# A change to a kernel

A Trainium2 kernel in Tile. Each change is traced through the code before it is run; then its result is given, and at the end why.

## The inputs

From the reference program:

~~~python
D_MODEL = 1024
BATCH = 1
SEQ = 512
DEPTH = 1
MEM_LEN = 256
HEAD_DIM = 64
N_MIXERS = 4
MIX_W = 256
Q_BLOCK = 128
NSA_HEADS = 4
NSA_KV_HEADS = 2
NSA_GROUP = NSA_HEADS // NSA_KV_HEADS
CMP_LEN = 32
CMP_STRIDE = 16
CMP_HID = 256
SEL_BLOCK = 64
SEL_TOPK = 8
WINDOW = 512
FORCE_SCORE = 1e4
SB_HEADS = 4
RNN_W = 256
RNN_BLOCKS = 4
RNN_BW = RNN_W // RNN_BLOCKS
CONV_W = 4
LRU_C = 8.0
MLA_HEADS = 4
MLA_Q_RANK = 192
MLA_KV_RANK = 128
MLA_NOPE = 64
MLA_ROPE = 32
MLA_V = 64
ROPE_THETA = 10000.0
X_HEADS = 4
X_HEAD_DIM = 128
N_GROUPS = 4
EXPERTS_PER_GROUP = 8
N_EXPERTS = N_GROUPS * EXPERTS_PER_GROUP
TOPK_IN_GROUP = 2
D_EXPERT = 512
EXPERT_CHUNK = 256
DN_ALPHA = (2.0 * DEPTH) ** 0.25
DN_BETA = (8.0 * DEPTH) ** -0.25
LN_EPS = 1e-5
RMS_EPS = 1e-6
IN_OFFSETS = tuple(int(o) for o in np.concatenate([[0], np.cumsum(IN_SPLITS)[:-1]]))
N_IN = sum(IN_SPLITS)
kernel_name = 'hybrid_nsa_sb_rglru_mla_hmoe_deepnorm'
~~~

The reference program's inputs, by name, type and shape:

~~~text
x: float32 [1, 512, 1024]
mem: float32 [1, 256, 1024]
w_in: float32 [1, 1024, 6764]
nsa_cmp_pos: float32 [1, 2, 32, 64]
nsa_cmp_w1: float32 [1, 2, 2048, 256]
nsa_cmp_w2: float32 [1, 2, 256, 64]
rnn_conv_w: float32 [1, 4, 256]
rnn_conv_b: float32 [1, 256]
rnn_ga_w: float32 [1, 4, 64, 64]
rnn_ga_b: float32 [1, 256]
rnn_gx_w: float32 [1, 4, 64, 64]
rnn_gx_b: float32 [1, 256]
rnn_lambda: float32 [1, 256]
mla_q_norm: float32 [1, 192]
mla_kv_norm: float32 [1, 128]
mla_w_uq: float32 [1, 192, 384]
mla_w_ukv: float32 [1, 128, 512]
w_branch: float32 [1, 4, 256, 1024]
w_out: float32 [1, 1024, 1024]
ln1_g: float32 [1, 1024]
ln1_b: float32 [1, 1024]
x_wq: float32 [1, 1024, 512]
x_wkv: float32 [1, 1024, 1024]
x_wo: float32 [1, 512, 1024]
ln2_g: float32 [1, 1024]
ln2_b: float32 [1, 1024]
moe_rg_w: float32 [1, 1024, 4]
moe_rg_b: float32 [1, 4]
moe_re_w: float32 [1, 1024, 32]
moe_re_b: float32 [1, 32]
moe_w_gu: float32 [1, 32, 1024, 1024]
moe_w_down: float32 [1, 32, 512, 1024]
ln3_g: float32 [1, 1024]
ln3_b: float32 [1, 1024]
~~~

## The kernel

This version passes the check below. Parts that the changes do not touch are left out, as marked.

~~~python
from contextlib import ExitStack
import numpy as np
import concourse.bass as bass
import concourse.bacc as bacc
import concourse.tile as tile
from concourse import mybir
from concourse.ap import dram_disjoint_views
from concourse.bass_utils import run_bass_kernel_spmd
F32 = mybir.dt.float32
F32R = mybir.dt.float32r
BF16 = mybir.dt.bfloat16
F16 = mybir.dt.float16
I32 = mybir.dt.int32
U32 = mybir.dt.uint32
AF = mybir.ActivationFunctionType
ALU = mybir.AluOpType
AX = mybir.AxisListType
PSUM = bass.MemoryType.PSUM
S = 512
D = 1024
NT = 4
NK = 8
E = 32
ALPHA = 2.0 ** 0.25
NEG = -1.0e30
SLOT = 64
SPAN = (0, 1), (0, 1, 2), (1, 2, 3), (2, 3)
RW = 40
IN_BUFS = 23
S_BUFS = 8
SW = 520
BR_BUFS = 4
_W = (256, 128, 128, 128, 128, 128, 128, 12, 256, 256, 256, 256, 256, 192, 128, 32, 4096)
_O = np.concatenate([[0], np.cumsum(_W)[:-1]]).astype(int)
(O_AQ, O_AKC, O_AVC, O_AKS, O_AVS, O_AKW, O_AVW, O_AG, O_BQ, O_BK, O_BV, O_CX, O_CG, O_DCQ, O_DCKV,
 O_DKR, O_MG) = [int(o) for o in _O]
N_IN = int(sum(_W))
T_KC, T_VC, T_Q0, T_Q1, T_KS, T_KW, T_MIX, T_BQ0, T_BQ1, T_BK0, T_BK1, T_CKV, T_CQ, T_X0, T_X1, T_G0, T_G1 = range(17)
def _r(a, n):
    return np.arange(a, a + n)
_TILES = [
    _r(O_AKC, 128), _r(O_AVC, 128), _r(O_AQ, 128), _r(O_AQ + 128, 128), _r(O_AKS, 128), _r(O_AKW, 128),
    np.concatenate([_r(O_DCQ + 128, 64), _r(O_DKR, 32), _r(O_AG, 12), np.full(20, N_IN)]),
    _r(O_BQ, 128), _r(O_BQ + 128, 128), _r(O_BK, 128), _r(O_BK + 128, 128),
    _r(O_DCKV, 128), _r(O_DCQ, 128),
    _r(O_CX, 128), _r(O_CX + 128, 128), _r(O_CG, 128), _r(O_CG + 128, 128),
]
_C_IDENT = 0
_C_ALIBI = 128
_C_CAUSAL = _C_ALIBI + 512
_C_SB1 = _C_CAUSAL + 512
_C_SB0 = _C_SB1 + 128
_C_END = _C_SB0 + 128
_C_CMP = _C_END
_C_ROPE = _C_CMP + 512
_C_PERM = _C_ROPE + 512
_C_ALL = _C_PERM + 128
_M_IOTA = 0
_M_IDX = 0
_M_GRP = 256
_M_SLOT = _M_GRP + 32
_M_LIM = _M_SLOT + 16
_M_END = _M_LIM + 8
_M_TRI = _M_END
_M_ALL = _M_TRI + 128
_P_CONVW = 0
_P_CONVB = 8
_P_GAB = 10
_P_GXB = 12
_P_LAM = 14
_P_QN = 16
_P_KVN = 18
_P_POS = 19
_P_W2 = 51
_P_END = _P_W2 + 256
# ... lines 76 to 110 left out
def _ktiles(w, n):
    k, c = w.shape
    return np.ascontiguousarray(w.reshape(k // 128, 128, c // n, n).transpose(2, 1, 0, 3))
def _prep(inp):
# ... lines 115 to 140 left out
    a["rw"] = np.ascontiguousarray(rw.reshape(8, 128, RW).transpose(1, 0, 2)).reshape(128, 8 * RW)
    a["gbt"] = np.concatenate([g[n][0].reshape(8, 128) for n in ("ln2_g", "ln2_b", "ln3_g", "ln3_b")]).T.copy()
    a["rb"] = np.concatenate([g["moe_rg_b"][0], np.full(4, -3.0e38, f), g["moe_re_b"][0]])[None, :]
    gu = g["moe_w_gu"][0].reshape(E, 4, 2, 128, 1024)
# ... lines 145 to 175 left out
def f32(ap):
    return ap.bitcast(F32)
class K:
    def __init__(self, tc, a, dbg=None):
        self.tc, self.nc, self.a, self.dbg = tc, tc.nc, a, dbg or {}
        self.n = 0
    def t(self, pool, shape, dt=F32, tag=None, bufs=None):
        self.n += 1
        kw = {} if bufs is None else {"bufs": bufs}
        return pool.tile(shape, dt, tag=tag, name=f"{tag}_{self.n}", **kw)
    def pool(self, st, name, bufs=1, **kw):
        return st.enter_context(self.tc.tile_pool(name=name, bufs=bufs, **kw))
    def dump(self, name, ap):
        if name in self.dbg:
            self.nc.sync.dma_start(self.dbg[name], ap)
    def raw(self, src, wp=None):
        t = self.t(wp or self.wp, [128, 1024], F32, "raw", 3)
        self.nc.sync.dma_start(t, src)
        return t
    def split(self, h, l, src):
        self.nc.scalar.activation(h, src, AF.Copy)
        self.nc.vector.tensor_tensor(l, src, f32(h), op=ALU.subtract)
    def wsplit(self, src, pool=False, r=None, wp=None):
        r = self.raw(src, wp) if r is None else r
        h = self.t(wp or self.wp, [128, 1024], F32R, "wh", 2 if wp is None else 3)
        l = self.t(wp or self.wp, [128, 1024], F32R, "wl", 2 if wp is None else 3)
        self.nc.scalar.activation(h, r, AF.Copy)
        (self.nc.gpsimd if pool else self.nc.vector).tensor_tensor(l, r, f32(h), op=ALU.subtract)
        return h, l
    def recip(self, t):
        for i in range(0, t.shape[1], 128):
            self.nc.vector.reciprocal(t[:, i:i + 128], t[:, i:i + 128])
    def mm(self, out, lhsT, rhs, start, stop):
        self.nc.tensor.matmul(out, lhsT, rhs, start=start, stop=stop, skip_group_check=True)
    def mm3(self, out, pairs, start=True, stop=True):
        n = len(pairs)
        for s in range(3):
            for i, (lh, ll, rh, rl) in enumerate(pairs):
                self.mm(out, ll if s == 2 else lh, rl if s == 1 else rh, start and s == 0 and i == 0,
                        stop and s == 2 and i == n - 1)
    def build(self):
        with ExitStack() as st:
            self.base = self.pool(st, "base")
            self.ident = self.t(self.base, [128, 128], F32, "ident")
            self.wp = self.pool(st, "wp")
            self.front()
            self.right = self.pool(st, "right", side="right")
            self.engines = {e.engine for e in (self.nc.tensor, self.nc.vector, self.nc.scalar)}
            with ExitStack() as order:
                self.mid(st, order)
                self.moe(st, order)
# ... lines 227 to 277 left out
    def cc(self, o, n):
        return self.cst[:, o - 128:o - 128 + n]
    def pp(self, o, n=1):
        return self.prm[:, o:o + n]
# ... lines 282 to 286 left out
        def weight(i, half):
            r, h, l = [z[:, 512 * half:512 * half + 512] for z in w[i]]
            nc.sync.dma_start(r, a["winf"][(T_KC, T_VC)[i]][:, 512 * half:512 * half + 512])
            nc.scalar.activation(h, r, AF.Copy)
            (nc.gpsimd if i else nc.vector).tensor_tensor(l, r, f32(h), op=ALU.subtract)
        def column(k):
            r = self.t(self.ip, [128, 512], F32, "in", IN_BUFS)
            nc.sync.dma_start(r, a["xT"][k])
            self.split(self.XH[:, k, :], self.XL[:, k, :], r)
# ... lines 296 to 306 left out
    def first_proj(self, w):
        ps = [self.t(self.ps, [128, 512], F32, "mm", 3) for _ in range(2)]
        for i in range(2):
            for k in range(NK):
                _, h, l = [z[:, 128 * k:128 * k + 128] for z in w[i]]
                for s, (x, y) in enumerate(((h, self.XH), (h, self.XL), (l, self.XH))):
                    self.mm(ps[i], x, y[:, k, :], k == 0 and s == 0, k == NK - 1 and s == 2)
        return ps
    def proj(self, t, r=None):
        h, l = self.wsplit(self.a["winf"][t], r=r)
        ps = self.t(self.ps, [128, 512], F32, "mm", 3)
        self.mm3(ps, [(h[:, 128 * k:128 * k + 128], l[:, 128 * k:128 * k + 128], self.XH[:, k, :], self.XL[:, k, :])
                      for k in range(NK)])
        return ps
    def copy_out(self, ps, tag=None, bufs=None):
        t = self.t(self.ip, [128, 512], F32, tag, bufs) if tag else self.t(self.fp, [128, SW], F32, "S", S_BUFS)[:, :512]
        self.nc.scalar.activation(t, ps, AF.Copy)
        return t
    def stack_q(self, ps, scales=(1.0, 1.0)):
        nc = self.nc
        out = []
        for i in range(2):
            own, oth = slice(64 * i, 64 * i + 64), slice(64 - 64 * i, 128 - 64 * i)
            s = self.t(self.ip, [128, 512], F32R, "in", IN_BUFS)
            nc.scalar.activation(s[own], ps[own], AF.Copy, scale=scales[i])
            nc.vector.scalar_tensor_tensor(s[oth], ps[own], scales[i], f32(s[own]), op0=ALU.mult, op1=ALU.subtract)
            out.append(s)
        return out
# ... lines 335 to 347 left out
    def nsa_gates(self):
        nc = self.nc
        p = self.t(self.ps, [128, 512], F32, "t", 2)
        for q in range(NT):
            nc.tensor.transpose(p[:, 128 * q:128 * q + 128], self.tmix[:, 128 * q:128 * q + 128], self.ident)
        g = self.t(self.cp, [128, 4, 12], F32, "g12")
        nc.scalar.activation(g, p.rearrange("p (q c) -> p q c", c=128)[:, :, 96:108], AF.Tanh, scale=0.5)
        nc.vector.tensor_scalar(g, g, 0.5, 0.5, op0=ALU.mult, op1=ALU.add)
        self.g12 = g
    def values(self):
        acc = [self.t(self.ps, [128, 512], F32, "mm", 3) for _ in range(3)] + [self.t(self.ps, [128, 512], F32, "o", 1)]
# ... lines 359 to 369 left out
    def gelu2(self, x, n):
        nc = self.nc
        s = self.stile()[:, :n]
        nc.scalar.activation(s, x, AF.Square)
        nc.vector.tensor_scalar(s, s, 0.044715, 1.0, op0=ALU.mult, op1=ALU.add)
        nc.vector.tensor_tensor(s, s, x, op=ALU.mult)
        nc.scalar.activation(s, s, AF.Tanh, scale=float(np.sqrt(2.0 / np.pi)))
        nc.vector.scalar_tensor_tensor(s, s, 1.0, x, op0=ALU.add, op1=ALU.mult)
        return s
    def stile(self):
        return self.t(self.fp, [128, SW], F32, "S", S_BUFS)
# ... lines 381 to 383 left out
        for i, src in enumerate(srcs):
# ... lines 385 to 404 left out
    def compress_hidden(self, c):
        ph = self.chid
        r = [[], []]
        for j in range(2):
            for i in range(2):
                t = self.t(self.ip, [128, 512], F32, "in", IN_BUFS)
                self.nc.sync.dma_start(t, self.a["w1"][2 * c + i][:, 512 * j:512 * j + 512])
                r[i].append(t)
        for j in range(4):
            for i in range(2):
                self.mm(ph[64 * i:64 * i + 64, 0:256], self.cw[i][c // 2][:, 4 * (c % 2) + j].rearrange("p g c -> p (g c)"),
                        r[i][j // 2][:, 256 * (j % 2):256 * (j % 2) + 256], c == 0 and j == 0, c == 3 and j == 3)
# ... lines 417 to 423 left out
        pt = self.t(self.ps, [128, 512], F32, "t", 2)
        for k in range(2):
            nc.tensor.transpose(pt[:, 128 * k:128 * k + 128], hid[:, 128 * k:128 * k + 128], self.ident)
        hT = self.stile()[:, :256].rearrange("p (k c) -> p k c", c=128)
# ... lines 428 to 469 left out
        pt = self.t(self.ps, [128, 512], F32, "t", 2)
# ... lines 471 to 495 left out
        tiles = []
# ... lines 497 to 513 left out
    def score64(self, qs, kh, kl):
        def f(q):
            n = max(256, 128 * (q + 1))
            ps = self.t(self.ps, [128, 512], F32, "s", 2)
            for i, k in enumerate((kh, kl)):
                self.mm(ps[:, :n], qs[:, 128 * q:128 * q + 128], k[:, :n], i == 0, i == 1)
            return ps
        return f
    def pv_pair(self, o, pairs, value, start, stop):
        for n, kt in enumerate((2, 3, 1, 0)):
            for i in (1, 0):
                self.mm(o[64 * i:64 * i + 64, 128 * kt:512], value(i, kt), pairs[i][kt][1], start and n == 0, stop and n == NT - 1)
    def branch(self, o):
        h = self.t(self.fp, [128, 512], F32R, "brh", BR_BUFS)
        l = self.t(self.fp, [128, 512], F32R, "brl", BR_BUFS)
        self.split(h, l, o)
        return h, l
# ... lines 531 to 543 left out
    def sb_proj(self):
        qs = self.stack_q(self.proj(T_BQ0)) + self.stack_q(self.proj(T_BQ1))
        ks = self.stack_k(self.proj(T_BK0)) + self.stack_k(self.proj(T_BK1))
        return qs, ks
# ... lines 548 to 581 left out
        nc, fp, ip, ps = self.nc, self.fp, self.ip, self.ps
# ... lines 583 to 669 left out
                def score(q, qh=qh, ql=ql, kh=khs[h], kl=kls[h]):
                    n = max(256, 128 * (q + 1))
                    sp = self.t(ps, [128, 512], F32, "s", 2)
                    tk = slice(128 * q, 128 * q + 128)
                    self.mm3(sp[:, :n], [(qh[0:96, tk], ql[0:96, tk], kh[0:96, :n], kl[0:96, :n])])
                    return sp
# ... lines 676 to 759 left out
    def merge(self, n, br, mix):
        nc, fp = self.nc, self.fp
        for c in range(2):
            uh = ul = None
            for d4 in range(4):
# ... lines 765 to 767 left out
                self.mm3(ps, [(h[:, 128 * k:128 * k + 128], l[:, 128 * k:128 * k + 128], self.XH[:, k, :], self.XL[:, k, :])
                              for k in range(NK)])
                g = self.t(fp, [128, 512], F32, "gate", 4)
                nc.scalar.activation(g, ps, AF.Tanh, scale=0.5)
# ... lines 772 to 785 left out
    def mixed(self, mix):
        nc = self.nc
        self.XH = self.t(self.base, [128, 8, 512], F32R, "XH")
        self.XL = self.t(self.base, [128, 8, 512], F32R, "XL")
        for d in range(8):
            nc.scalar.activation(self.XH[:, d, :], mix[d], AF.Copy, scale=0.5)
            nc.vector.scalar_tensor_tensor(self.XL[:, d, :], mix[d], 0.5, f32(self.XH[:, d, :]), op0=ALU.mult, op1=ALU.subtract)
    def load_ln(self, pool, name, tag=None, bufs=None, queue=None):
        src = self.a[name]
        out = []
        for i in range(2):
            t = self.t(pool, [128, 1024], F32, tag[i] if tag else f"ln{i}", bufs)
            (queue or self.nc.gpsimd).dma_start(t, bass.AP(tensor=src.tensor, offset=src.offset + 1024 * i, ap=[[0, 128], [1, 1024]]))
            out.append(t)
        return out
    def residual(self, stat, q, ch, p, scale):
        z = self.xt[q][:, 512 * ch:512 * ch + 512]
        self.nc.vector.scalar_tensor_tensor(z, z, scale, p, op0=ALU.mult, op1=ALU.add, accum_out=stat[:, ch:ch + 1])
    def norm_whole(self, z, stat, scr):
        nc = self.nc
        c = lambda i: stat[:, i:i + 1]
        nc.vector.tensor_scalar(c(2), c(0), c(1), -1.0 / D, op0=ALU.add, op1=ALU.mult)
        nc.scalar.activation(scr, z, AF.Square, bias=c(2), accum_out=c(3))
        nc.vector.tensor_scalar(c(4), c(3), 1.0 / D, 1e-5, op0=ALU.mult, op1=ALU.add)
        nc.gpsimd.tensor_tensor(c(5), c(4), self.mhalf, op=ALU.pow)
    def norm_square(self, stat, q, ch, scr):
        c = lambda i: stat[:, i:i + 1]
        if ch == 0:
            self.nc.vector.tensor_scalar(c(8), c(0), -2.0 / D ** 1.5, None, op0=ALU.mult)
        cs = slice(512 * ch, 512 * ch + 512)
        self.nc.scalar.activation(scr, self.xt[q][:, cs], AF.Square, scale=D ** -0.5, bias=c(8), accum_out=c(3 + ch))
    def norm_stats(self, stat):
        nc = self.nc
        c = lambda i: stat[:, i:i + 1]
        nc.vector.tensor_tensor(c(9), c(1), c(0), op=ALU.subtract)
        nc.vector.tensor_scalar(c(2), c(0), c(1), -1.0 / D, op0=ALU.add, op1=ALU.mult)
        nc.vector.tensor_scalar(c(7), c(9), -1.0 / D ** 2, None, op0=ALU.mult)
        nc.vector.tensor_scalar(c(7), c(9), c(7), 1e-5, op0=ALU.mult, op1=ALU.add)
    def norm_rstd(self, stat):
        nc = self.nc
        c = lambda i: stat[:, i:i + 1]
        nc.vector.scalar_tensor_tensor(c(3), c(3), c(7), c(4), op0=ALU.add, op1=ALU.add)
        nc.gpsimd.tensor_tensor(c(5), c(3), self.mhalf, op=ALU.pow)
        nc.gpsimd.tensor_tensor(c(6), c(2), c(5), op=ALU.mult)
    def norm_apply(self, z, stat, gb):
        nc = self.nc
        c = lambda i: stat[:, i:i + 1]
        for h in range(2):
            cs = slice(512 * h, 512 * h + 512)
            nc.vector.scalar_tensor_tensor(z[:, cs], z[:, cs], c(2), gb[0][:, cs], op0=ALU.add, op1=ALU.mult)
            nc.vector.scalar_tensor_tensor(z[:, cs], z[:, cs], c(5), gb[1][:, cs], op0=ALU.mult, op1=ALU.add)
    def gains(self, ps, ch, src=None):
        src = self.gba if src is None else src
        out = []
        for i in range(2):
            p = self.t(ps, [128, 512], F32, "s", 2)
            for k in range(4):
                r = NK * i + 4 * ch + k
                self.mm(p[:, 128 * k:128 * k + 128], src[:, r:r + 1].to_broadcast([128, 128]), self.ident, True, True)
            out.append(p)
        return out
    def rejoin(self, qs):
        for q in qs:
            self.xt[q] = self.t(self.right, [128, 1024], F32, f"xt{q}", 1)
            self.nc.gpsimd.indirect_dma_start(out=self.xt[q], out_offset=None, in_=self.zd[:, :],
                                              in_offset=bass.IndirectOffsetOnAxis(ap=self.idx[:, q:q + 1], axis=0))
    def respread(self, qs):
        if qs[0] == 0:
            self.XH, self.XL = [[self.t(self.wp, [128, 1024], F32R, tag, 2) for _ in range(2)] for tag in ("wh", "wl")]
        elif qs[0] == 2:
            base = self.t(self.base, [128, 4, 1024], F32R, "XH")
            self.XH += [base[:, 0, :], base[:, 2, :]]
            self.XL += [base[:, 1, :], base[:, 3, :]]
        for q in qs:
            self.nc.scalar.activation(self.XH[q], self.xt[q], AF.Copy)
            self.nc.vector.tensor_tensor(self.XL[q], self.xt[q], f32(self.XH[q]), op=ALU.subtract)
    def regain(self, ch, gb, qs):
        for q in qs:
            z = self.xt[q][:, 512 * ch:512 * ch + 512]
            self.nc.vector.tensor_tensor(z, z, gb[0], op=ALU.mult)
            self.nc.vector.tensor_tensor(z, z, gb[1], op=ALU.add)
    def mid(self, outer, order):
        nc, a = self.nc, self.a
        self.xt = []
        for q in range(NT):
            t = self.t(self.right, [128, 1024], F32, f"xt{q}")
# ... lines 872 to 880 left out
        with ExitStack() as st:
# ... lines 882 to 891 left out
            XH, XL = self.XH, self.XL
            with ExitStack() as sw:
                pre = self.pool(sw, "pre", side="right")
                def product(acc, w, kk, q):
                    tk, (h, l) = slice(128 * q, 128 * q + 128), w
                    self.mm3(acc, [(XH[:, 2 * kk + i, tk], XL[:, 2 * kk + i, tk], h[:, 512 * i:512 * i + 512],
                                    l[:, 512 * i:512 * i + 512]) for i in range(2)], start=kk == 0, stop=kk == 3)
                def chunk(j):
                    return self.wsplit(a["wout"][j], wp=pre if 3 <= j < 7 else None)
                acc = [self.t(ps, [128, 512], F32, "acc", 4) for _ in range(NT)]
                for kk in range(4):
                    w = chunk(kk)
                    for q in range(NT):
                        product(acc[q], w, kk, q)
                for q in range(NT):
                    self.residual(stat[q], q, 0, acc[q], ALPHA)
                w = [chunk(4 + kk) for kk in range(4)]
                for q in range(NT):
                    acc = self.t(ps, [128, 512], F32, "acc", 4)
                    for kk in range(4):
                        product(acc, w[kk], kk, q)
                    self.residual(stat[q], q, 1, acc, ALPHA)
            self.ringA = self.pool(outer, "ringA", side="right", reuse_waits="tile")
            for c in range(2):
# ... lines 916 to 921 left out
            for f in range(4):
                h, l = self.wsplit(a["wk"][f], pool=True)
                p = self.t(ps, [128, 512], F32, "s", 2)
                self.mm3(p[:, :256], [(h[:, 128 * k:128 * k + 128], l[:, 128 * k:128 * k + 128], mh[k], ml[k])
                                      for k in range(NK)])
                self.split(kh[:, f, :], kl[:, f, :], p[:, :256])
            qhl = [self.t(mp, [128, 512], F32R, t, 3) for t in ("qh", "ql")]
# ... lines 929 to 940 left out
            TH = self.t(self.base, [128, 8, 512], F32R, "XH")
            TL = self.t(self.base, [128, 8, 512], F32R, "XL")
# ... lines 943 to 960 left out
            nc.gpsimd.dma_start(rb[:, 1], bass.AP(tensor=a["rb"].tensor, offset=a["rb"].offset, ap=[[0, 128], [1, RW]]))
            gbt = self.gbt = self.t(self.right, [128, 32], F32, "gbt")
            nc.gpsimd.dma_start(gbt, a["gbt"])
            self.route_init(mq, self.t(mq, [128, 128], F32, "ones"))
            self.router_weights(pt0, mq, ps, rw, rb, gbt)
            oh, ol, oh3, ol3 = [self.t(mw, [128, 4, n], F32R, t) for n, t in ((384, "oh"), (384, "ol"), (128, "oh3"), (128, "ol3"))]
            scale = 128.0 ** -0.5
# ... lines 968 to 970 left out
            def run(g):
                for _ in g:
                    pass
            qs = []
            def project(f):
                h, l = ws[f]
                p = self.t(ps, [128, 512], F32, "acc", 4)
                for s in range(3):
                    for k in range(NK):
                        self.mm(p, (l if s == 2 else h)[:, 128 * k:128 * k + 128], (TL if s == 1 else TH)[:, k, :],
                                s == 0 and k == 0, s == 2 and k == NK - 1)
                        if s == 1 and k == 3:
                            yield
                qh, ql = [self.t(mp, [128, 512], F32R, t, 3) for t in ("qh", "ql")] if f else qhl
                self.split(qh, ql, p)
                qs.append((qh, ql))
            probs = {}
            raws = {}
            def score(f):
                products(f)
                soften(f)
# ... lines 992 to 1005 left out
            def soften(f):
                sm, sps = raws[f]
                tiles = []
                for b in range(2):
                    pt = self.t(mp, [128, 2, 256], F32, "P", 4) if f + b else p0
                    for i in range(2):
                        j = 2 * b + i
                        nc.scalar.activation(pt[:, i, :], sps[b][:, i, :], AF.Exp, bias=sm[:, 1, j:j + 1], scale=scale,
                                             accum_out=sm[:, 2, j:j + 1])
                    tiles.append(pt)
                for b in range(2):
                    cs = slice(2 * b, 2 * b + 2)
# ... lines 1018 to 1035 left out
            def attend(f):
                po = self.t(ps, [128, 512], F32, "acc", 4)
                for m in range(2):
                    self.mm(po, vm[:, m, 128 * f:128 * f + 128], probs[f][m], m == 0, m == 1)
                self.split(oh[:, f, :], ol[:, f, :], po[:, :384])
                self.split(oh3[:, f, :], ol3[:, f, :], po[:, 384:])
            acc, wide = {}, []
            def widen(k, pool):
                if k < 2:
                    h = self.t(self.wp, [128, 1024], F32R, "wh", 2)
                    l = self.t(self.wp, [128, 1024], F32R, "wl", 2)
                else:
                    h, l = base[:, 2 * k - 4, :], base[:, 2 * k - 3, :]
                nc.scalar.activation(h, raw[k], AF.Copy)
                (nc.gpsimd if pool else nc.vector).tensor_tensor(l, raw[k], f32(h), op=ALU.subtract)
                wide.append((h, l))
            def out(q, ch, ks, tag="acc"):
                cs = slice(512 * ch, 512 * ch + 512)
                tk, oq = (slice(0, 128), (oh3, ol3)) if q == 3 else (slice(128 * q, 128 * q + 128), (oh, ol))
                if (q, ch) not in acc:
                    acc[q, ch] = self.t(ps, [128, 512], F32, tag, 4 if tag == "acc" else 2)
                for k in ks:
                    h, l = wide[k]
                    for s in range(3):
                        self.mm(acc[q, ch], oq[s == 2][:, k, tk], (l if s == 1 else h)[:, cs],
                                k == 0 and s == 0, k == 3 and s == 2)
# ... lines 1062 to 1103 left out
            def rest(q, ch):
                self.residual(stat[q], q, ch, acc[q, ch], ALPHA)
                square(q, ch)
            def square(q, ch):
                self.norm_square(stat[q], q, ch, self.t(mq, [128, 1024], BF16, "sq")[:, :512])
                if ch == 1:
                    self.norm_stats(stat[q])
            def turn_z(q, ch):
                if ch == 0:
                    zT[q] = self.t(mq, [128, 8, 128], F32, "zT", 2)
                p = self.t(ps, [128, 512], F32, "t", 2)
                for k in range(4):
                    kk = 4 * ch + k
                    nc.tensor.transpose(p[:, 128 * k:128 * k + 128], self.xt[q][:, 128 * kk:128 * kk + 128], self.ident)
                nc.scalar.activation(zT[q][:, 4 * ch:4 * ch + 4, :], p.rearrange("p (k c) -> p k c", c=128), AF.Copy)
            def logits(q, ks=range(NK)):
                if q not in pls:
                    pls[q] = pls[q - 1][:, 256:512] if q % 2 else self.t(ps, [128, 512], F32, "s", 2)
                for k in ks:
                    self.mm(pls[q][:, :RW], zT[q][:, k, :], rw[:, k, :], k == 0, k == NK - 1)
            def spread(q):
                z = self.xt[q]
                nc.scalar.activation(z, z, AF.Identity, scale=stat[q][:, 5:6], bias=stat[q][:, 6:7])
                nc.scalar.dma_start(self.zd[128 * q:128 * q + 128, :], z)
                nc.scalar.activation(self.XH[q], z, AF.Copy)
            def lower(q):
                nc.vector.tensor_tensor(self.XL[q], self.xt[q], f32(self.XH[q]), op=ALU.subtract)
            def pick(q):
                return self.route(mq, q, pls[q][:, :RW], rb, stat[q])
            def choose(*g, n=99):
                while g and n:
                    g = [r for r in g if next(r, self) is None]
                    n -= 1
            hot = {}
            def mark(q):
                yield from self.place(mq, q, pls[q][:, 128:128 + E])
                hot[q] = yield from self.onehot_steps(q, self.sid[q], 256)
# ... lines 1141 to 1145 left out
            def layer(k):
                for t in late:
                    out(*t, [k])
# ... lines 1149 to 1228 left out
    def records(self, pool, tag):
        self.rec = self.t(pool, [128, NT, 8], F32, tag)
        self.eidx = [self.rec[:, q, 0:2] for q in range(NT)]
        self.rk = [self.rec[:, q, 2:4] for q in range(NT)]
        self.w = self.rec[:, :, 4:6]
# ... lines 1234 to 1254 left out
    def parts(self, src, t, r):
        nc = self.nc
        nc.vector.tensor_copy(t[:, 0], src)
        for i in (1, 2):
            nc.vector.tensor_tensor(r, r if i == 2 else src, t[:, i - 1], op=ALU.subtract)
            nc.vector.tensor_copy(t[:, i], r)
        return t
# ... lines 1262 to 1278 left out
    def sort_records(self, ps):
        p = self.t(ps, [128, 512], F32, "s", 2)
        for t in range(NT):
            for q in range(NT):
                self.mm(p[:, 24 * t:24 * t + 24].rearrange("p (i c) -> p i c", c=8), self.perm[q][:, 128 * t:128 * t + 128],
                        self.rec3[:, :, q], q == 0, q == NT - 1)
        return p
    def use_records(self, mp, p, ps):
# ... lines 1287 to 1303 left out
        nc.vector.tensor_tensor(sid, sid, big, op=ALU.add)
    def router_weights(self, bw, mp, ps, rw, rb, gbt):
        nc = self.nc
        bw = bw[:, :8 * RW].rearrange("p (k c) -> p k c", c=RW)
        sw = self.t(mp, [128, 2, RW], F32, "sw")
        nc.vector.tensor_tensor(bw, rw, gbt[:, 8:16].unsqueeze(2).to_broadcast([128, 8, RW]), op=ALU.mult)
        nc.vector.tensor_tensor(rw, rw, gbt[:, 0:8].unsqueeze(2).to_broadcast([128, 8, RW]), op=ALU.mult)
        for i, w in enumerate((rw, bw)):
            nc.vector.tensor_reduce(sw[:, i], w.rearrange("p k c -> p c k"), axis=AX.X, op=ALU.add)
        p = self.t(ps, [128, 512], F32, "s", 2)
        self.mm(p[:, :2 * RW], self.ones, sw.rearrange("p a c -> p (a c)"), True, True)
        nc.vector.tensor_copy(rb[:, 0], p[:, 0:RW])
        nc.vector.tensor_tensor(rb[:, 1], rb[:, 1], p[:, RW:2 * RW], op=ALU.add)
# ... lines 1317 to 1383 left out
    def count(self, mp, ps):
        nc = self.nc
        p = self.t(ps, [128, 512], F32, "s", 2)
        self.mm(p[:, 0:NT], self.tri[:, 128:129].to_broadcast([128, 128]), self.bad, True, True)
        more = self.t(mp, [128, 2], F32, "more")
        nc.vector.tensor_reduce(more[:, 0:1], p[:, 0:NT], axis=AX.X, op=ALU.max)
        nc.vector.tensor_scalar(more[:, 1:2], more[:, 0:1], 0.0, float(S), op0=ALU.is_gt, op1=ALU.mult)
        nc.vector.tensor_tensor(more[:, 0:1], self.most, more[:, 1:2], op=ALU.add)
        nc.vector.tensor_copy(self.cnt, more[:, 0:1])
# ... lines 1393 to 1409 left out
    def slot_rows(self, mp, p):
        nc = self.nc
        span = SPAN[p // 4]
        cs = slice(128 * span[0], 128 * span[-1] + 128)
        c = self.mc[:, _M_SLOT + p:_M_SLOT + p + 1]
        ohT = self.t(mp, [128, 512], F32R, "ohT", 2)
        ws = self.t(mp, [128, 3], F32, "ws", 3)
        nc.vector.tensor_scalar(ohT[:, cs], self.rows[0][:, cs], c, None, op0=ALU.is_equal)
        nc.vector.scalar_tensor_tensor(ohT[:, cs], self.rows[1][:, cs], c, f32(ohT[:, cs]), op0=ALU.is_equal, op1=ALU.add)
        for j in range(2):
            e = self.t(self.m0, [128, 512], F32, "wt", 2)
            nc.vector.scalar_tensor_tensor(e[:, cs], self.rows[j][:, cs], c, self.rows[2 + j][:, cs], op0=ALU.is_equal, op1=ALU.mult, accum_out=ws[:, j:j + 1])
        nc.vector.tensor_tensor(ws[:, 2:3], ws[:, 0:1], ws[:, 1:2], op=ALU.add)
        return ohT, ws[:, 2:3]
    def onehot_steps(self, q, rel, n):
        nc = self.nc
        oh = self.t(self.m0, [128, 256], F32R, f"oh{q}", 1)[:, :n]
        io = self.mc[:, _M_IOTA:_M_IOTA + n]
        t = self.t(self.m0, [128, 512], F32, "wt", 2)[:, :256][:, :n]
        nc.vector.tensor_scalar(t, io, rel[:, 0:1], None, op0=ALU.is_equal)
        yield
        nc.vector.scalar_tensor_tensor(oh, io, rel[:, 1:2], t, op0=ALU.is_equal, op1=ALU.add)
        return oh
    def onehots(self, rel, n, tiles=range(NT)):
        steps = [self.onehot_steps(q, rel[q], n) for q in tiles]
        out = []
        for i in range(0, len(steps), 2):
            for g in steps[i:i + 2]:
                next(g)
            out += [self.last(g) for g in steps[i:i + 2]]
        return dict(zip(tiles, out))
    def last(self, g):
        try:
            while True:
                next(g)
        except StopIteration as e:
            return e.value
    def weigh(self, rel, n):
        nc = self.nc
        io = self.mc[:, _M_IOTA:_M_IOTA + n]
        wo = [self.t(self.m0, [128, 256], F32, f"oh{q}", 1)[:, :n] for q in range(NT)]
        for q in range(NT):
            t = [self.t(self.m0, [128, 512], F32, "wt", 2)[:, :256][:, :n] for _ in range(2)]
            for j in range(2):
                nc.vector.tensor_scalar(t[j], io, rel[q][:, j:j + 1], self.w[:, q, j:j + 1], op0=ALU.is_equal, op1=ALU.mult)
            nc.vector.tensor_tensor(wo[q], t[0], t[1], op=ALU.add)
        return wo
    def collect(self, oh, q, bs, blocks=None, first=0, final=NT - 1, parts=(0, 1)):
        for b in bs:
            p = (blocks or self.blocks)[b]
            for i in range(2):
                d = 2 * b + i
                for j in parts:
                    xs = (self.XH, self.XL)[j]
                    self.mm(p[:, i, :oh.shape[1]], xs[q][:, 128 * d:128 * d + 128], oh, q == first and i == 0 and j == 0, q == final and j == 1)
    def deliver(self, p, b, dst):
        for k, t in enumerate(dst):
            w = t.shape[2]
            for d in (2 * b, 2 * b + 1):
                self.nc.scalar.activation(t[:, d, :], p[:, d - 2 * b, w * k:w * k + w], AF.Identity,
                                          scale=self.gbt[:, d:d + 1], bias=self.gbt[:, NK + d:NK + d + 1])
    def gather(self, ps, oh, dst, work=iter(())):
        for b in range(4):
            p = self.t(ps, [128, 2, 256], F32, "acc", 4)
            for q in oh:
                self.collect(oh[q], q, [b], {b: p}, min(oh), max(oh))
            self.deliver(p, b, dst)
            next(work, None)
            next(work, None)
    def slots(self, mp, ps, wo, cols):
        nc = self.nc
        n = cols.stop - cols.start
        pt = self.t(ps, [128, 512], F32, "s", 2)
        for q in range(NT):
            nc.tensor.transpose(pt[:n, 128 * q:128 * q + 128], wo[q][:, cols], self.ident)
        ohT = self.t(mp, [128, 512], F32R, "ohT", 2)
        ws = self.t(mp, [128, 1], F32, "ws", 3)
        nc.scalar.activation(ohT[:n], pt[:n], AF.Copy, accum_out=ws[:n])
        nc.vector.tensor_scalar(ohT[:n], pt[:n], 0.0, None, op0=ALU.not_equal)
        return ohT, ws
    def combine(self, ps, rows, ohT, yh, yl, tiles=range(NT), wide=False, sums={}, chs=(0, 1)):
        for i in range(len(chs) * len(tiles)):
            ch, q = chs[i // len(tiles)], tiles[i % len(tiles)]
            cs = slice(512 * ch, 512 * ch + 512)
            p = self.t(ps, [128, 512], F32, "acc", 4) if wide == 2 or wide and i % 4 > 1 else self.t(ps, [128, 512], F32, "s", 2)
            self.mm(p, ohT[:rows, 128 * q:128 * q + 128], yh[:rows, cs], True, False)
            self.mm(p, ohT[:rows, 128 * q:128 * q + 128], yl[:rows, cs], False, True)
            z = self.xt[q][:, cs]
            kw = {"accum_out": sums[q][:, ch:ch + 1]} if q in sums else {}
            self.nc.vector.scalar_tensor_tensor(z, z, 1.0, p, op0=ALU.mult, op1=ALU.add, **kw)
            yield
    def halves(self, mp):
        t = self.t(mp, [128, 1024], F32, "hh", 1)
        return t[:, :512], t[:, 512:]
    def load(self, u, slot):
        src, (lo, hi, whole) = self.src[u], slot
        self.got[u], self.slot[u] = (lo, hi), slot
        if whole is not None and u not in self.apart:
            self.nc.sync.dma_start(whole, src)
        else:
# ... lines 1510 to 1517 left out
    def pair(self, t):
        return t[:, 0:1024], t[:, 1024:2048], t
    def load_first(self):
        a = self.a
        self.src = []
# ... lines 1523 to 1525 left out
        self.got, self.slot, self.eaten, self.later = {}, {}, set(), []
        n = len(self.src)
        self.apart = {n - 2, n - 1}
        order = [*range(n - 14), *range(n - 12, n - 4), n - 14, n - 13, *range(n - 4, n)]
        self.in_ring = [j for j in order if j not in self.once and j not in self.again.values()]
        for j in self.in_ring[:len(self.homes)]:
            self.load(j, self.homes[self.ci]())
# ... lines 1533 to 1535 left out
    def eat(self, *us):
        self.eaten.update(us)
        size = len(self.homes)
        while self.ci < len(self.in_ring) and self.in_ring[self.ci - size] in self.eaten:
            self.load(self.in_ring[self.ci], self.homes[self.ci % size]())
            self.ci += 1
        for u in us:
            if u in self.again:
                self.load(self.again[u], self.slot[u])
    def hidden(self, pg, xg, p, k):
        us = [12 * p + 2 * (k // 2) + i for i in range(2)]
        for ch in range(2):
            for i in (1, 0):
                self.mm(pg[ch][64 * i:64 * i + 64], xg[:, k, 64 * i:64 * i + 64],
                        self.got[us[i]][k % 2][:, 512 * ch:512 * ch + 512], k == 0, k == NK - 1)
        if k % 2:
            self.eat(*us)
    def activate(self, mp, pg):
        h, hT = self.halves(mp)
        with self.tc.high_priority():
            self.nc.scalar.activation(h, pg[0], AF.Silu)
            self.nc.vector.tensor_tensor(h, h, pg[1], op=ALU.mult)
        return h, hT
    def turn(self, ps, h, hT):
        pt = self.t(ps, [128, 512], F32, "t", 2)
        with self.tc.high_priority():
            for k in range(4):
                self.nc.tensor.transpose(pt[:, 128 * k:128 * k + 128], h[:, 128 * k:128 * k + 128], self.ident)
            if isinstance(hT, list):
                for i, t in enumerate(hT):
                    self.nc.scalar.activation(t, pt[:, 256 * i:256 * i + 256], AF.Copy)
            else:
                self.nc.scalar.activation(hT, pt, AF.Copy)
    def down(self, ps, hT, p):
        py = [self.t(ps, [128, 512], F32, "t", 2) for _ in range(2)]
        quarters = [y[:, 256 * i:256 * i + 256] for y in py for i in range(2)]
        for c in range(4):
            self.down_quarter(quarters, hT, p, c, (1, 0))
        return py
    def down_quarter(self, py, hT, p, c, experts):
        us = [12 * p + 8 + 2 * (c // 2) + i for i in range(2)]
        for k in range(4):
            t = hT[k // 2][:, 128 * (k % 2):] if isinstance(hT, list) else hT[:, 128 * k:]
            for i in experts:
                self.mm(py[c][64 * i:64 * i + 64], t[:, 64 * i:64 * i + 64],
                        self.got[us[i]][c % 2][:, 256 * k:256 * k + 256], k == 0, k == 3)
        if c % 2:
            self.eat(*[us[i] for i in experts])
    def scaled(self, py, ws, chs=(0, 1), y=None):
        nc = self.nc
        yh, yl = y or [self.t(self.m2, [128, 1024], F32R, tag, 1) for tag in ("yh", "yl")]
        for ch in chs:
            cs = slice(512 * ch, 512 * ch + 512)
            nc.scalar.activation(yh[:, cs], py[ch], AF.Copy, scale=ws)
            nc.vector.scalar_tensor_tensor(yl[:, cs], py[ch], ws, f32(yh[:, cs]), op0=ALU.mult, op1=ALU.subtract)
        return yh, yl
    def ship(self, q):
        o, ix, z = self.views.pop(), self.idx[:, q:q + 1], self.xt[q]
        self.nc.gpsimd.indirect_dma_start(out=o, out_offset=bass.IndirectOffsetOnAxis(ap=ix, axis=0), in_=z, in_offset=None)
    def settle(self, q, stat):
        for ch in range(2):
            self.norm_square(stat, q, ch, self.t(self.m0, [128, 512], F32, "wt", 2))
        self.norm_stats(stat)
        self.norm_rstd(stat)
        self.norm_apply(self.xt[q], stat, self.gb3)
        self.ship(q)
    def finish(self, mp, ps, hT, p, ohT, ws, between):
        nc = self.nc
        stat = self.t(mp, [128, 16, 2], F32, "stat")
        span = SPAN[-1]
        v = lambda i: stat[:, i]
        c = lambda i, q: stat[:, i, q - span[0]:q - span[0] + 1]
        py, acc = {}, {}
        def down(b):
            py[b] = self.t(ps, [128, 512], F32, "st"[b % 2], 2)[:, :256]
            self.down_quarter(py, hT, p, b, (1, 0))
        def scale(b):
            o = y[b % 2][:, b // 2]
            nc.scalar.activation(o[:, 0], py[b], AF.Copy, scale=ws)
            nc.vector.scalar_tensor_tensor(o[:, 1], py[b], ws, f32(o[:, 0]), op0=ALU.mult, op1=ALU.subtract)
        def spill(b):
            t = self.t(ps, [128, 512], F32, "acc", 4)
            acc[b] = [t[:, 256 * n:256 * n + 256] for n in range(2)]
            for i in range(2):
                for n, q in enumerate(span):
                    self.mm(acc[b][n], ohT[:, 128 * q:128 * q + 128], y[b % 2][:, b // 2, i], i == 0 and n == 0, i == 1)
        def add(b):
            for n, q in enumerate(span):
                z = self.xt[q][:, 256 * b:256 * b + 256]
                nc.vector.scalar_tensor_tensor(z, z, 1.0, acc[b][n], op0=ALU.mult, op1=ALU.add, accum_out=c(b, q))
        def square(b):
            for q in span:
                nc.scalar.activation(self.t(self.m0, [128, 512], F32, "wt", 2)[:, :256], self.xt[q][:, 256 * b:256 * b + 256], AF.Square,
                                     scale=D ** -0.5, bias=c(4, q), accum_out=c(5 + b, q))
        def tt(o, x, y, op):
            nc.vector.tensor_tensor(v(o), v(x), v(y), op=op)
        def stt(o, x, s, y, op0, op1):
            nc.vector.scalar_tensor_tensor(v(o), v(x), s, v(y), op0=op0, op1=op1)
# ... lines 1634 to 1664 left out
        stt(10, 10, -1.0, 10, ALU.mult, ALU.mult)
        gb = self.gb3
        def part(q, h):
            cs = slice(512 * h, 512 * h + 512)
            return self.xt[q][:, cs], gb[0][:, cs], gb[1][:, cs]
        def centre(q, h):
            z, g, _ = part(q, h)
            nc.vector.scalar_tensor_tensor(z, z, c(9, q), g, op0=ALU.add, op1=ALU.mult)
        def apply(q, h):
            z, _, b = part(q, h)
            nc.vector.scalar_tensor_tensor(z, z, c(11, q), b, op0=ALU.mult, op1=ALU.add)
# ... lines 1676 to 1701 left out
    def overflow_expert(self, m1, mp, ps, off, eid, gu, dn):
# ... lines 1703 to 1709 left out
        xg = self.t(mp, [128, 8, 128], F32, "xg", 2)[:, :, :SLOT]
# ... lines 1711 to 1713 left out
        def stream(src, n, width, parts):
            for c in range(n):
                w = self.t(self.m2, [128, 1024], F32, ("yh", "yl")[c % 2], 1)
                nc.gpsimd.dma_start(w, src[0, c // 2, :, 1024 * (c % 2):1024 * (c % 2) + 1024])
                for i in range(1024 // width):
                    out, lhs, start, stop = parts(c, i)
                    self.mm(out[:SLOT], lhs, w[:, width * i:width * i + width], start, stop)
        pg = [self.t(ps, [128, 512], F32, "acc", 4) for _ in range(2)]
        stream(gu, NK, 512, lambda c, i: (pg[i], xg[:, c, :], c == 0, c == NK - 1))
        h, hT = self.halves(mp)
        nc.scalar.activation(h[:SLOT], pg[0][:SLOT], AF.Silu)
        nc.vector.tensor_tensor(h[:SLOT], h[:SLOT], pg[1][:SLOT], op=ALU.mult)
        pt = self.t(ps, [128, 512], F32, "s", 2)
        for k in range(4):
            nc.tensor.transpose(pt[:, SLOT * k:SLOT * k + SLOT], h[:SLOT, 128 * k:128 * k + 128], self.ident[:SLOT, :SLOT])
        nc.scalar.activation(hT[:, :4 * SLOT], pt[:, :4 * SLOT], AF.Copy)
        py = [self.t(ps, [128, 512], F32, "t", 2) for _ in range(2)]
        stream(dn, 4, 256, lambda c, k: (py[c // 2][:, 256 * (c % 2):256 * (c % 2) + 256], hT[:, SLOT * k:SLOT * k + SLOT], k == 0, k == 3))
        yh = self.t(self.m2, [128, 1024], F32R, "yh", 1)
        yl = self.t(self.m2, [128, 1024], F32R, "yl", 1)
        for ch in range(2):
# ... lines 1735 to 1739 left out
    def moe(self, st, order):
        nc, ps = self.nc, self.ops
# ... lines 1742 to 1749 left out
        whole += [*[self.t(self.ringB, [128, 2048], F32, f"ring{i}") for i in range(3)], self.left[:, 0, :], self.left[:, 1, :]]
        tail = [self.t(r, [128, 2048], F32, f"ring{i}") for r, n in zip(rings, (4, 1)) for i in range(n)]
        split = [(self.lone[i], self.lone[j], None) for i, j in ((4, 0), (1, 2))]
        ring = [self.pair(t) for t in whole[:7]] + split[:1] + [self.pair(t) for t in whole[7:]] + split[1:] + [self.pair(t) for t in tail]
        self.homes = [lambda s=s: s for s in ring]
        one = lambda pool, tag, bufs=1: self.t(pool, [128, 1024], F32, tag, bufs)
        held = []
        def part(i):
            if not held:
                held.append(self.t(self.base, [128, 4, 1024], F32, "XH").rearrange("p (a b) c -> p a (b c)", b=2))
            return self.pair(held[0][:, i, :])
        self.once = {7: lambda: (self.lone[3], one(mp, "hh"), None), 8: lambda: (one(self.m2, "yh"), one(self.m2, "yl"), None),
                     9: lambda: (one(self.right, "xt0"), one(self.right, "xt1"), None),
                     10: lambda: (one(self.wp, "wh", 2), one(self.wp, "wl", 2), None),
                     11: lambda: (one(self.wp, "wh", 2), one(self.wp, "wl", 2), None),
                     21: lambda: part(0), 22: lambda: part(1), 23: lambda: (one(self.right, "xt2"), one(self.right, "xt3"), None)}
        self.again = {21: 36, 22: 37, 23: 38}
        n = E // 2
        def prep(qd):
            if qd:
                nc.vector.tensor_scalar(self.sids, self.sids, -256.0, None, op0=ALU.add)
            return self.onehots(self.sid, 256, SPAN[qd // 2])
        def fetch(oh, work):
            xg = [self.t(mp, [128, 8, 128], F32, "xg", 2) for _ in range(2)]
            self.gather(ps, oh, xg, work)
            return xg
        self.load_first()
        xgs = [self.t(mp, [128, 8, 128], F32, "xg", 2) for _ in range(2)]
        for b in range(4):
            self.deliver(self.blocks[b], b, xgs)
        self.route_weights(m1, self.sp_counts)
        self.permutation(m1)
        done = None
        stats = self.t(m1, [128, 2, 10], F32, "st")
        stats = [stats[:, q] for q in (0, 1)]
        sums = {7: {0: stats[0]}, 11: {1: stats[1]}}
        for p in range(n):
            span = SPAN[(p - 1) // 4] if p else ()
            end = {"chs": (0,), "wide": 0} if p == n - 1 else {"wide": 1 + (p == 1)}
            work = iter(()) if done is None else self.combine(ps, 128, *done, tiles=span, sums=sums.get(p - 1, {}), **end)
            if p == n // 2 - 1:
                ohT, ws = self.slot_rows(m1, p)
                for _ in work:
                    pass
                self.overflow(m1, mp, ps)
            pg = [self.t(ps, [128, 512], F32, "acc" if p else "t", 4 if p else 2) for _ in range(2)]
            for k in range(NK):
                self.hidden(pg, xgs[p % 2], p, k)
                if p and k == 0 and p != n // 2 - 1:
                    ohT, ws = self.slot_rows(m1, p)
                if p % 2 and p + 1 < n and k == 3:
                    oh = prep((p + 1) // 2)
                if p == 3 and k == 3:
                    self.rejoin((2, 3))
                if p == n - 1 and k == 3:
                    for _ in work:
                        pass
            if p == 1:
                self.respread((0, 1))
            h, hT = self.activate(mp, pg)
            if p == n - 2:
                hT = [self.t(self.m0, [128, 256], F32, f"oh{i}", 1) for i in range(2)]
            if p == n - 1:
                before = self.t(ps, [128, 512], F32, "t", 2)
                quarters = {c: before[:, 256 * (c - 2):256 * (c - 2) + 256] for c in (2, 3)}
                self.down_quarter(quarters, last[0], p - 1, 2, (1, 0))
                self.turn(ps, h, hT)
                self.down_quarter(quarters, last[0], p - 1, 3, (1, 0))
                self.scaled({1: before}, last[1], (1,), done[1:])
                def between():
                    for _ in self.combine(ps, 128, *done, tiles=span, wide=2, chs=(1,)):
                        pass
                self.finish(mp, ps, hT, p, ohT, ws, between)
                break
            if p == 0:
                rec = self.sort_records(ps)
            elif p == 1:
                gb = self.gains(ps, 0)
            else:
                for _ in range(4):
                    next(work, None)
            self.turn(ps, h, hT)
            if p == 0:
                self.use_records(m1, rec, ps)
            elif p == 1:
                self.regain(0, gb, (0, 1))
            else:
                for _ in work:
                    pass
            if p == 1:
                py = self.down(ps, hT, p)
            if p in (3, 4):
                self.respread((p - 1,))
            if p == 3:
                py = self.down(ps, hT, p)
            if p % 2 and p + 1 < n:
                xgs = fetch(oh, iter(()))
            if p == 1:
                gb = self.gains(ps, 1)
                self.regain(1, gb, (0, 1))
                for _ in work:
                    pass
            if p == n - 2:
                py = self.t(ps, [128, 512], F32, "t", 2)
                for c in range(2):
                    self.down_quarter({c: py[:, 256 * c:256 * c + 256]}, hT, p, c, (1, 0))
                last = hT, ws
                done = (ohT, *self.scaled({0: py}, ws, (0,)))
                continue
            if p not in (1, 3):
                py = self.down(ps, hT, p)
            if p == 0:
                self.token_rows(m1, ps)
                ohT, ws = self.slot_rows(m1, p)
                self.rejoin((0, 1))
            done = (ohT, *self.scaled(py, ws))
            if p == 4:
                for ch in range(2):
                    self.regain(ch, self.gains(ps, ch), (2, 3))
            if p == 8:
                self.gb3 = [self.t(self.wp, [128, 1024], F32, tag, 2) for tag in ("wh", "wl")]
                for ch in range(2):
                    for t, g in zip(self.gb3, self.gains(ps, ch, self.gbt[:, 2 * NK:])):
                        nc.scalar.activation(t[:, 512 * ch:512 * ch + 512], g, AF.Copy)
            if p in (9, 13):
                self.settle(p // 12, stats[p // 12])
        order.close()
_IN = ("cst", "mcst", "x", "xT", "winf", "wv", "wing", "wbr", "wout", "wq", "wk", "wxv", "memT", "wxo", "ln1", "ln2", "ln3",
       "rw", "rb", "gbt", "gu", "dn", "w1", "prm", "wsm")
def kernel(**inputs):
    arrays = _prep(inputs)
    nc = bacc.Bacc("TRN2", target_bir_lowering=False, num_devices=1, dynamic_dma_scratch_size=1024)
    a = {n: nc.dram_tensor(n, arrays[n].shape, F32, kind="ExternalInput").ap() for n in _IN}
    a["out"] = nc.dram_tensor("out", (S, D), F32, kind="ExternalOutput").ap()
    with tile.TileContext(nc, schedule_with_timeline_sim=True) as tc:
        K(tc, a).build()
    r = run_bass_kernel_spmd(nc, [arrays], core_ids=[0])
    return r.results[0]["out"].reshape(1, S, D)
~~~

## The check

Each version is built for the chip and then run in the instruction-level simulator with its race detector on. The run must end, and the outputs must be finite and agree with the reference within bounds. A version can fail by a data race, a semaphore race, a deadlock, NaN or inf, wrong values, a read of memory that it has not written, or a refusal by the build. The simulator fills memory that was never written with NaN and refuses most reads of bytes that still belong to an earlier tile. Tile gives a tile its slot at its first write; tiles of one tag take their slots in the order in which the code first writes them, while other ready work may be reordered; a deadlock over slots is found when the kernel is built. The race detector takes semaphore waits and drains, with what follows from them, as order. Queue order serves between TensorE's matmuls and transposes, except in the row-tile case below; on another engine it does not order a compute instruction's write after an earlier compute instruction's read, whatever the distance. It also counts as data races, when nothing orders them, two engines on one PSUM bank and 32-partition quadrant, reads included; two matmuls from different row tiles of one tiling mode into one bank and quadrant; and two Pool instructions in which different Q7 cores both read or both write the same 16 partitions, the cores being counted from each operand's start partition. A wait on an engine's compute instruction covers its earlier compute instructions. Most reads of SBUF or PSUM bytes last written under another tensor's name are refused, padding included.

## Change 1, to the kernel above

~~~diff
--- before.py
+++ after.py
@@ -30,6 +30,7 @@
 S_BUFS = 8
 SW = 520
 BR_BUFS = 4
+OVER = 5
 _W = (256, 128, 128, 128, 128, 128, 128, 12, 256, 256, 256, 256, 256, 192, 128, 32, 4096)
 _O = np.concatenate([[0], np.cumsum(_W)[:-1]]).astype(int)
 (O_AQ, O_AKC, O_AVC, O_AKS, O_AVS, O_AKW, O_AVW, O_AG, O_BQ, O_BK, O_BV, O_CX, O_CG, O_DCQ, O_DCKV,
@@ -834,11 +835,11 @@
             cs = slice(512 * h, 512 * h + 512)
             nc.vector.scalar_tensor_tensor(z[:, cs], z[:, cs], c(2), gb[0][:, cs], op0=ALU.add, op1=ALU.mult)
             nc.vector.scalar_tensor_tensor(z[:, cs], z[:, cs], c(5), gb[1][:, cs], op0=ALU.mult, op1=ALU.add)
-    def gains(self, ps, ch, src=None):
+    def gains(self, ps, ch, src=None, tag="s"):
         src = self.gba if src is None else src
         out = []
         for i in range(2):
-            p = self.t(ps, [128, 512], F32, "s", 2)
+            p = self.t(ps, [128, 512], F32, tag, 2 if tag == "s" else 4)
             for k in range(4):
                 r = NK * i + 4 * ch + k
                 self.mm(p[:, 128 * k:128 * k + 128], src[:, r:r + 1].to_broadcast([128, 128]), self.ident, True, True)
@@ -1565,7 +1566,8 @@
                 for i, t in enumerate(hT):
                     self.nc.scalar.activation(t, pt[:, 256 * i:256 * i + 256], AF.Copy)
             else:
-                self.nc.scalar.activation(hT, pt, AF.Copy)
+                self.nc.scalar.activation(hT[:, :256], pt[:, :256], AF.Copy)
+                self.nc.vector.tensor_copy(hT[:, 256:], pt[:, 256:])
     def down(self, ps, hT, p):
         py = [self.t(ps, [128, 512], F32, "t", 2) for _ in range(2)]
         quarters = [y[:, 256 * i:256 * i + 256] for y in py for i in range(2)]
@@ -1787,7 +1789,7 @@
             span = SPAN[(p - 1) // 4] if p else ()
             end = {"chs": (0,), "wide": 0} if p == n - 1 else {"wide": 1 + (p == 1)}
             work = iter(()) if done is None else self.combine(ps, 128, *done, tiles=span, sums=sums.get(p - 1, {}), **end)
-            if p == n // 2 - 1:
+            if p == OVER:
                 ohT, ws = self.slot_rows(m1, p)
                 for _ in work:
                     pass
@@ -1795,7 +1797,7 @@
             pg = [self.t(ps, [128, 512], F32, "acc" if p else "t", 4 if p else 2) for _ in range(2)]
             for k in range(NK):
                 self.hidden(pg, xgs[p % 2], p, k)
-                if p and k == 0 and p != n // 2 - 1:
+                if p and k == 0 and p != OVER:
                     ohT, ws = self.slot_rows(m1, p)
                 if p % 2 and p + 1 < n and k == 3:
                     oh = prep((p + 1) // 2)
@@ -1865,11 +1867,11 @@
             done = (ohT, *self.scaled(py, ws))
             if p == 4:
                 for ch in range(2):
-                    self.regain(ch, self.gains(ps, ch), (2, 3))
+                    self.regain(ch, self.gains(ps, ch, tag=("s", "acc")[ch]), (2, 3))
             if p == 8:
                 self.gb3 = [self.t(self.wp, [128, 1024], F32, tag, 2) for tag in ("wh", "wl")]
                 for ch in range(2):
-                    for t, g in zip(self.gb3, self.gains(ps, ch, self.gbt[:, 2 * NK:])):
+                    for t, g in zip(self.gb3, self.gains(ps, ch, self.gbt[:, 2 * NK:], ("s", "acc")[ch])):
                         nc.scalar.activation(t[:, 512 * ch:512 * ch + 512], g, AF.Copy)
             if p in (9, 13):
                 self.settle(p // 12, stats[p // 12])
~~~

### Trace

1. The diff, hunk by hunk.
   - `OVER = 5` is a new module constant.
   - `gains` takes `tag="s"`. Its PSUM tile `[128, 512]` F32 is one bank, with 2 buffers for "s" and 4 for any other tag.
   - `turn`, non-list branch: one ACT copy of `pt` (tag "t") into `hT` becomes an ACT copy of columns 0..255 and a DVE copy of columns 256..511.
   - `moe`: the overflow test `p == n // 2 - 1` (n = 16, so 7) becomes `p == OVER`.
   - `moe`: the `slot_rows` exclusion moves from 7 to 5 likewise.
   - `moe`, p = 4 and p = 8: the second `gains` (ch = 1) uses tag "acc" instead of "s".

2. Name and signature. `OVER` is at module level, and both uses read it from inside a method. The call `self.gains(ps, ch, self.gbt[:, 2 * NK:], ("s", "acc")[ch])` fills `src` and `tag` by position. The p = 1 calls keep tag "s". Nothing is unbound.

3. PSUM total. Tags "acc" 4, "s" 2 and "t" 2 make 8 banks of 2 KiB, and the Trainium skill gives 8 per partition. "acc" is already requested with 4 buffers by `pg`, `gather` and `combine`, so the new request adds no slot.

4. The "acc" ring at p = 4. Which tiles are live when `gains(..., tag="acc")` writes?
   - The `pg` pair of p = 4 was read by `activate`: `Silu` on `pg[0]`, then the multiply with `pg[1]`.
   - The combine for p = 4 has `wide` 1, so i = 2 and 3 take "acc"; each is read by its own `scalar_tensor_tensor`. `for _ in work: pass` runs before `down`.
   - `fetch` runs only at odd p.
   - So by the time `gains` runs, every earlier "acc" tile has had its last reader traced. The two new tiles are written by four matmuls each and read by `regain`: `z * gb[0]`, then `+ gb[1]`. No later write to them is held up by something after it.

   At p = 5 the drained combine and overflow ask for "acc" next, after those readers. No slot cycle forms.

5. The same at p = 8. The combine for p = 8 is drained before `down`. Tiles for ch = 1 are read by the ACT copies into `gb3`. `pg` of p = 9 is later in the code. Each `gains` matmul has start and stop True on its own 128 columns, so clearing the written-bits over the bank harms no open sum: nothing accumulates there. This closes.

6. `turn`: are ACT and DVE on one bank at once? `pt[:, :256]` and `pt[:, 256:]` lie in the same 2 KiB bank and the same four quadrants. The check counts two reads by two engines there as a race, and the Trainium skill's PSUM page says reads against reads raise the collision too. The two copies write disjoint bytes of `hT`, so no data dependence separates them.
   - Both halves, however, belong to one tile `pt`. Tile tracks same-bank accesses by two engines within a tensor and serialises them with a semaphore, whatever the columns.
   - No `tile_critical` surrounds `turn`; `high_priority` does, which changes at most order and not tracking.

   The DVE copy therefore waits for the ACT copy or the reverse. The split gains little time, but it is ordered.

7. Legality of the DVE copy. PSUM F32 source, SBUF F32 destination: `halves` gives `t[:, 512:]` of an F32 "hh" tile. One PSUM input is allowed. The full `hT` is written: 256 + 256 columns. `down_quarter` reads `hT[:, 128*k:]` with k = 0..3; k = 2 and 3 now depend on the DVE write, k = 0 and 1 on ACT. Tile sees both writers. An fp32 copy is value-preserving, as the previous one was.

8. Where does the new branch run? At p = 14 `hT` is a list, so the old branch is taken. At p = 15 `turn` takes the new one, `finish` reads `hT`, and `before` holds the other "t" slot. `pt` gets its slot after `pg` has left "acc" only, so "t" is not short: `last`'s `py` was read by `scaled` at p = 14. Could the DVE copy deadlock with the combine's adds, which free "s"? The transposes need only `h` and a "t" slot, neither of which waits on work traced after them.

9. Overflow at p = 5: what state does it need? The bodies of `overflow` and the start of `overflow_expert` are left out, so only visible resources can be checked.
   - XH/XL, all four: `respread((0, 1))` at p = 1, `(2,)` at p = 3, `(3,)` at p = 4. The list entries for 2 and 3 are made when `qs[0] == 2`. All are written before p = 5.
   - The base "XH" storage also carried units 36 and 37, eaten at p = 3, k = 1; the `respread` at p = 3 comes later.
   - `xt`: 0 and 1 are regained at p = 1. 2 and 3 are rejoined at p = 3 and regained at the end of p = 4, just before p = 5. Adding a further term to `xt` at p = 5 is therefore after the gain.

10. Later users. `sums` at p = 8 takes the row sums of `xt[0]` and `settle(0, ...)` is at p = 9; overflow still precedes both. XH[0] gives its slot to `gb3` at p = 8, after p = 5.

11. The "xg" slots. `fetch` at p = 3 made the tiles for p = 4 and 5. At the start of p = 5, `xgs[0]` was last read by `hidden` at p = 4, so overflow's `xg` takes that slot while `xgs[1]` stays live. `fetch` at p = 5 then takes the `xgs[1]` slot, after `hidden`, and the overflow slot. At p = 7 it was the same: 5 and 7 are both odd. An even p would have needed both tiles live. This closes on parity.

12. "yh", "yl", "hh", "ohT", "oh{q}". `for _ in work` drains the combine of p = 4 before overflow rewrites "yh"/"yl". "hh" of p = 4 was consumed by `down`. `oh0..2` from `prep(2)` at p = 3 were consumed by `fetch` at p = 3. `ohT` has two buffers: p = 5's own and the drained one.

13. `sids`. `prep` subtracts 256 each time. At p = 7 overflow saw three shifts (-768), at p = 5 two (-512). Does overflow use `sids`? `self.sid` appears in `onehots` for the normal path; overflow's `rel` is in unseen lines. No printed line ties overflow to the shift, so nothing can be held against it. A dependence would also matter only where overflow work actually runs.

14. p = 7 is now an ordinary trip: `slot_rows` at k = 0, four `next(work)`, then the rest. Its span is `SPAN[1]`, six combine steps, the same as p = 6. `ohT` is defined exactly once for p = 5 and for p = 7.

15. Weighing. No certain fault was met. The riskiest new access is the pair of ACT and DVE reads of one bank in `turn`, closed by both being slices of the single tile `pt`, which Tile serialises by bank. The remaining doubt is the left-out overflow body and its relation to `sids`. The forecast is that the version passes.

Verdict before the run: it passes the check (chance of passing: 85 in 100).

### Result

The version passed the check. It also gave the right result on a Trainium2 chip.

## Why change 1 passed

A near version deadlocked:

~~~text
DeadlockException: Deadlock detected!
Tile xg_1275_6663 (needed by I-6601, BassTileConditionalBlock from kernel.py::1694) is waiting for a slot of tag 'xg' of pool 'moe1' (bufs=2); all of that tag's slots are held by xg_1241_6439, xg_1242_6440.
If the tiles on a line above must be live at the same time, raise bufs= for their tag or give some of them another tag.
  line 1886, in kernel: with tile.TileContext(nc, schedule_with_timeline_sim=True) as tc:
~~~

From that version to this one:

~~~diff
--- before.py
+++ after.py
@@ -31,5 +31,5 @@
 SW = 520
 BR_BUFS = 4
-OVER = 6
+OVER = 5
 _W = (256, 128, 128, 128, 128, 128, 128, 12, 256, 256, 256, 256, 256, 192, 128, 32, 4096)
 _O = np.concatenate([[0], np.cumsum(_W)[:-1]]).astype(int)
~~~

The riskiest edit is the move of `self.overflow` to trip 5. It asks for an extra `xg` through `xg = self.t(mp, [128, 8, 128], F32, "xg", 2)`, before that trip's `hidden`. `fetch` runs only under `if p % 2 and p + 1 < n`, so trip 3 fills both slots for trips 4 and 5. `OVER = 5` is odd: when overflow begins, `xgs[0]` has had its last reader in trip 4, so its slot is free and only `xgs[1]` is live. Trip 7 was safe for the same reason.

With `OVER = 6`, trip 5's `fetch` has just made the tiles for trips 6 and 7, and both readers come after overflow in the code. The message says this: `xg_1275_6663`, needed by a `BassTileConditionalBlock`, waits while `xg_1241_6439` and `xg_1242_6440` hold all slots (likely those two). The rule, from code and message: with `bufs=2`, a third tile cannot start while two are still to be read.

The other risk, ACT and DVE reading one bank in `turn`, holds because both slices belong to one tile `pt`, and Tile serialises two engines on one bank within a tensor.

The trace in hindsight. Step 11 decided it: it followed the two "xg" slots and said "An even p would have needed both tiles live", which the near version's deadlock confirms. Step 6 closed the bank hazard of the two copies correctly. The recounts agree: 4 + 2 + 2 banks in step 3, units 36 and 37 at k = 1 in step 9, shifts of -512 and -768 in step 13, six combine steps in step 14.

Steps 9, 12 and 13 rested partly on left-out lines of `overflow` and `overflow_expert`, and step 8 partly on those of `finish`. The passes settle the build and the tested input. They do not settle step 13's doubt about `sids` if the conditional blocks were not entered, which the printed lines do not show.

To carry over. When a block that takes an extra tile of a two-buffer tag moves to another loop trip, list which tiles of that tag are still to be read at its new place; where refills come in pairs, the trip's parity can decide. When a PSUM copy is split over two engines, check that both slices belong to one tile.
